# A change to a kernel

A Trainium2 kernel in raw Bass. Each change is traced through the code before it is run; then its result is given, and at the end why.

## The inputs

From the reference program:

~~~python
D_MODEL = 1024
BATCH = 1
SEQ = 512
DEPTH = 1
DEC_BATCH = 8
DEC_SEQ = 8
PAST_LEN = 1024
PAGE_SIZE = 128
HEAD_DIM = 64
N_Q_HEADS = 8
N_KV_HEADS = 2
GQA_GROUP = N_Q_HEADS // N_KV_HEADS
ATTN_WIDTH = N_Q_HEADS * HEAD_DIM
WINDOW = 128
ATTN_BLOCK = WINDOW
ROPE_THETA = 10000.0
N_GMLP_HEADS = 8
GMLP_HEAD_DIM = 64
GMLP_WIDTH = N_GMLP_HEADS * GMLP_HEAD_DIM
CHUNK = 128
MIX_WIDTH = ATTN_WIDTH + GMLP_WIDTH
Q_END = ATTN_WIDTH
K_END = Q_END + N_KV_HEADS * HEAD_DIM
V_END = K_END + N_KV_HEADS * HEAD_DIM
GU_END = V_END + GMLP_WIDTH
IN_WIDTH = GU_END + GMLP_WIDTH
N_MEM = 256
MEM_HEADS = 4
MEM_HEAD_DIM = 64
MEM_WIDTH = MEM_HEADS * MEM_HEAD_DIM
PEER_HEADS = 8
N_KEYS = 128
N_EXPERTS = N_KEYS * N_KEYS
PEER_TOPK = 16
D_KEY = 256
D_HALF = D_KEY // 2
PEER_BLOCK = 128
EPS = 1e-6
NEG_INF = -1e30
kernel_name = 'hymba_swa_sgu_peer_decode_step'
~~~

The reference program's inputs, by name, type and shape:

~~~text
x_prompt: float32 [1, 512, 1024]
x_sample: float32 [8, 8, 1024]
mem_prompt: float32 [1, 256, 1024]
cache_swa_k: float32 [1, 8, 128, 2, 64]
cache_swa_v: float32 [1, 8, 128, 2, 64]
cache_mem_k: float32 [1, 8, 256, 4, 64]
cache_mem_v: float32 [1, 8, 256, 4, 64]
g_mix: float32 [1, 1024]
w_in: float32 [1, 1024, 1792]
attn_sinks: float32 [1, 8]
g_sgu: float32 [1, 8, 64]
w_spatial: float32 [1, 8, 128, 128]
b_spatial: float32 [1, 8, 128]
g_attn_out: float32 [1, 512]
g_gmlp_out: float32 [1, 512]
w_out: float32 [1, 1024, 1024]
g_cross: float32 [1, 1024]
g_mem: float32 [1, 1024]
w_cq: float32 [1, 1024, 256]
w_mk: float32 [1, 1024, 256]
w_mv: float32 [1, 1024, 256]
w_co: float32 [1, 256, 1024]
g_ffn: float32 [1, 1024]
w_peer_q: float32 [1, 1024, 2048]
peer_sub_keys: float32 [1, 8, 2, 128, 128]
peer_u: float32 [1, 16384, 1024]
peer_v: float32 [1, 16384, 1024]
g_final: float32 [1024]
~~~

## The kernel

This version passes the check below. Parts that the changes do not touch are left out, as marked.

~~~python
from contextlib import ExitStack
import numpy as np
import concourse.bass as bass
from concourse import mybir
F32 = mybir.dt.float32
BF16 = mybir.dt.bfloat16
U32 = mybir.dt.uint32
ALU = mybir.AluOpType
ACT = mybir.ActivationFunctionType
AX_X = mybir.AxisListType.X
P = 128
D = 1024
KD = D // P
TILES = 5
NTOK = TILES * P
SAMPLES, SAMPLE_LEN = 8, 8
NS = SAMPLES * SAMPLE_LEN
PAST = 1024
HD = 64
HEADS, KV, GROUP = 8, 2, 4
NMEM = 256
MHEADS = 4
PHEADS, NKEYS, TOPK = 8, 128, 16
EPS = 1e-6
NEG = -1e30
LOWEST = -3.4028235e38
BLOCKS = 4 + 4 * PHEADS
SLOT_PHASES = ((0, (0, 1, 2, 3, 4)), (10, (0, 1, 2, 3, 4, 5)), (30, (0, 1, 2, 3, 4, 5, 7)),
               (140, (0, 1, 2, 3, 4, 5)), (270, tuple(range(9))))
WCO_BACK = 200
ROW = 2 * D
DIAGS = 6
HALF = 64
INW = 1792
CHUNKS = ((0, 512), (512, 768), (768, 1280), (1280, 1792))
ORDER = (1, 0, 2, 3, 4)
W_ORDER = [0, 4, 3, 2, 6, 1, 5, 7]
NTH = [ORDER.index(t) + 1 for t in range(TILES)]
def shape_tables():
# ... lines 40 to 44 left out
    t["eps"] = np.full((P, 1), EPS)
    t["iota"] = np.broadcast_to(np.arange(TOPK), (P, TOPK))
    seq, head, tok = r // 32, (r // 8) % 4, r % 8
    t["headsel"] = (head[:, None] == np.arange(4)[None]) * 1.0
# ... lines 49 to 71 left out
def laid_out(x):
# ... lines 73 to 87 left out
    t["gains"] = np.concatenate(cols + [bias, np.tile(bias[0:8], (16, 1))], axis=1)
# ... lines 89 to 94 left out
def hybrid_step(nc, I, O):
    ctx = ExitStack()
    with ctx:
        def sb(name, n, dt=F32):
            return ctx.enter_context(nc.sbuf_tensor(name, [P, n], dt))
        def sem(name):
            return ctx.enter_context(nc.semaphore(name))
        x_res = sb("x_res", TILES * D)
        A = sb("A", 16384)
        R = sb("R", 30272)
        ident = sb("ident", P)
        band = sb("band", 2 * P)
        eps = sb("eps", 1)
        iota = sb("iota", TOPK)
        headsel = sb("headsel", 4)
        gather = sb("gather", 2 * P)
# ... lines 111 to 116 left out
        ps = ctx.enter_context(nc.psum_tensor("ps", [P, 8 * 512], F32))
        def bank(n, w=512):
            return ps[:, n * 512:n * 512 + w]
        def v3(ap, a):
            return ap.rearrange("p (a b) -> p a b", a=a)
        def xr(t):
            return x_res[:, t * D:(t + 1) * D]
        LO, HI, ALL = slice(0, HALF), slice(HALF, P), slice(0, P)
        BOTH = v3(bank(7), 2)
        NEXT = v3(bank(6), 2)
        def quarter(n):
            return bank(7 - n // 2)[:, n % 2 * 256:(n % 2 + 1) * 256]
        def attn_rows(t):
            return LO if t == 0 else ALL
        def gate_rows(t):
            return HI if t == 0 else ALL
        def width(t):
            return NS if t == 0 else P
# ... lines 135 to 142 left out
        def w_pq(h):
            n = W_ORDER.index(h)
            return v3(A[:, n * ROW:(n + 1) * ROW], KD)
# ... lines 146 to 158 left out
        PROJ = (8192, 12288, 13952, 15616, 8192)
        def q_rows(t):
            return R[:, PROJ[t]:PROJ[t] + 512]
        def k_rows(t):
            return R[:, PROJ[t] + 512:PROJ[t] + 640]
        def v_rows_of(t):
            a = 8832 if t == 0 else 27904 + (t - 1) * P
            return R[:, a:a + P]
        def gu_rows(t):
            a = PROJ[t] + (768 if t in (0, 4) else 640)
            return R[:, a:a + 512]
        def gv_rows(t):
            a = PROJ[t] + (1280 if t in (0, 4) else 1152)
            return R[:, a:a + 512]
# ... lines 173 to 186 left out
        def M(t):
            a = 19456 + (t - 2) * D
            return v3(R[:, a:a + D], KD)
        w_cq2 = v3(R[:, 20480:22528], KD)
        def xn(t):
            a = 22528 + t % 2 * D
            return R[:, a:a + D]
# ... lines 194 to 198 left out
        def tile_T(t):
            return T0 if t == 0 else T1 if t == 1 else M(t)
        def qT_of(t):
            return qT_one if t == 1 else M(t)[:, 0:4]
        def expert_T(t):
            return T0 if t == 0 else T1 if t % 2 else M(2)
        mkT = v3(R[:, 26112:26624], 2)
        OU = R[:, 26624:27136]
# ... lines 207 to 212 left out
        def kT_of(t):
            return kT0 if t == 0 else R[:, 27392 + (t - 1) * P:27392 + t * P]
        def qcT(t):
            a = 27136 if t == 1 else 27392 + (t - 2) * 256
            return v3(R[:, a:a + 256], 2)
# ... lines 218 to 279 left out
        h_std, h_rows, h_tr, h_T = (sem(n) for n in ("h_std", "h_rows", "h_tr", "h_T"))
        n_std, n_rows, n_tr, n_T = (sem(n) for n in ("n_std", "n_rows", "n_tr", "n_T"))
        p_std, p_rows, p_tr, p_T, p_q, p_qo = (sem(n) for n in ("p_std", "p_rows", "p_tr", "p_T", "p_q", "p_qo"))
        wo_done, x1_out = sem("wo_done"), sem("x1_out")
# ... lines 284 to 294 left out
        pq_q, pq_qo, pq_t, pq_to, pq_s, pq_so = (sem(n) for n in ("pq_q", "pq_qo", "pq_t", "pq_to", "pq_s", "pq_so"))
        best_ready, gexp_ready, idx_ready = sem("best_ready"), sem("gexp_ready"), sem("idx_ready")
        landed = [sem(f"landed{i}") for i in range(len(slots))]
        gate_ready = sem("gate_ready")
        u_used, v_used = sem("u_used"), sem("v_used")
        gelu_ready, coef_ready, diag_ready, acc_added = (
            sem(n) for n in ("gelu_ready", "coef_ready", "diag_ready", "acc_added"))
        fin_std, fin_y = sem("fin_std"), sem("fin_y")
        block = ctx.enter_context(nc.Block())
        G_MIX, G_MEM, G_MRG, G_CRS = range(4)
        def chain_of(eng, s):
            state = [0]
            def count(ins):
                ins.then_inc(s, 1)
                state[0] += 1
            def hold():
                eng.wait_ge(s, state[0])
            def chain(ins):
                count(ins)
                hold()
            return chain, count, hold
        def tile_of(b):
            return (b + 4) // 8
        def tile_end(t):
            return TOPK * (8 * t + 4)
        def starts_tile(b):
            return b == 0 or b % 8 == 4
        def slot_table():
            last = {}
            for g in range(BLOCKS * TOPK):
                held = max((p for p in SLOT_PHASES if p[0] <= g), key=lambda p: p[0])[1]
                n = min(held, key=lambda i: (last.get(i, -1), held.index(i)))
                last[n] = g
                yield n
        slot_of = list(slot_table())
        def arrivals(g):
            return 16 * slot_of[:g + 1].count(slot_of[g])
        def held_by(g):
            return max((e for e in range(g) if slot_of[e] == slot_of[g]), default=None)
        PREP_AT = {1: -1, 2: 122, 3: 204, 4: 236}
        QUERY_AT = {1: 5, 2: 134, 3: 212, 4: 244}
        CROSS_AT = {1: 8, 2: 138, 3: 216, 4: 248}
        FFN_AT = {1: 28, 2: 158, 3: 237, 4: 16 * 23 + 2}
        UNIT_AT = (22, 29, 36, 43, 50, 57)
        OUT_AT = (75, 79, 83, 89, 93, 97, 103, 107, 111, 117, 121, 125)
        def query_at(s):
            return (s - 2) * TOPK + (8 if s in (4, 12) else 0)
        def query_steps(g):
            return [(s, g - query_at(s)) for s in range(BLOCKS) if 0 <= g - query_at(s) < 2 * TOPK]
        def units():
            return ((2 + u // 2, u % 2, u, at) for u, at in enumerate(UNIT_AT))
        def heads_in(r):
            return (2 * r, 2 * r + 1, 4 + 2 * r, 5 + 2 * r)
        def out_tile(n):
            return 2 + n % 3 if n < 9 else (2, 3, 4)[n - 9]
        def x1_ready(t):
            return 8 + t
        PIECES = ((LO, LO, 0, 0), (HI, HI, 1, 0), (LO, HI, 0, 1), (HI, LO, 1, 1))
        FINAL_SLOT = {18: 0, 19: 1, 21: 2, 29: 3}
        @block.sync
        def _(sp):
            def load(dst, src, s):
                sp.dma_start(dst, src).then_inc(s, 16)
            load(gains[:, :], I["gains"][:, :], ld_gains)
            for i in range(2):
                k = slice(4 * i, 4 * i + 4)
                load(mem_T[:, k], v3(I["memT"][:, :], KD)[:, k], ld_memT[i])
                load(w_mkv[:, k], v3(I["w_mkv"][:, :], KD)[:, k], ld_wmkv[i])
            def load_xT(t):
                src = I["x_sampleT"] if t == 0 else I["x_promptT"][:, (t - 1) * D:t * D]
                load(tile_T(t), v3(src, KD), ld_xT[t])
            def load_win(c):
                a, b = CHUNKS[c]
                load(w_in[c], v3(I["w_in"][:, KD * a:KD * b], KD), ld_win[c])
            def load_wpq(h):
                n = W_ORDER.index(h)
                load(w_pq(h), v3(I["w_pq"][:, n * ROW:(n + 1) * ROW], KD), ld_wpq[h % 4])
            load_xT(1)
            load_win(0)
            load(eps[:, :], I["tab_eps"][:, :], ld_tab)
            load(xr(1), I["x_prompt"][0, 0:P, :], ld_x[1])
            load(rot, v3(I["tab_rot"][:, :], TILES), ld_rot)
            for c in range(1, 4):
                load_win(c)
            load_xT(0)
            flat = I["x_sample"].rearrange("a b d -> (a b) d")
            load(xr(0)[LO], flat, ld_x[0])
            load(xr(0)[HI], flat, ld_x[0])
# ... lines 383 to 475 left out
        def _(pool):
            def small(dst, src):
                pool.dma_start(dst, src).then_inc(ld_small, 16)
# ... lines 479 to 481 left out
            pool.memset(q_bd, 0.0).then_inc(qbd_zero, 1)
            for b in range(BLOCKS):
                pool.wait_ge(idx_ready, b + 1)
                for k in range(TOPK):
                    g = b * TOPK + k
                    if held_by(g) is not None:
                        pool.wait_ge(v_used, held_by(g) + 1)
# ... lines 489 to 505 left out
        def _(act):
# ... lines 507 to 509 left out
            def mem_norm():
                act.wait_ge(ld_mem, 16)
                for j in range(2):
                    count(act.activation(junk[j], mem_x[:, j, :], ACT.Square, accum_out=ss_m[:, j:j + 1]))
                hold()
                act.activation(ss_m, ss_m, ACT.Sqrt, bias=eps[:, 0:1], scale=1.0 / D).then_inc(m_std, 1)
            def mix_norm(t):
                act.wait_ge(ld_x[t], 16 if t in (1, 2) else 32)
                chain(act.activation(junk[0], xr(t), ACT.Square, accum_out=ss_x[:, t:t + 1]))
                act.activation(ss_x[:, t:t + 1], ss_x[:, t:t + 1], ACT.Sqrt, bias=eps[:, 0:1], scale=1.0 / D)\
                   .then_inc(x_std, 1)
            def mem_out(j):
                act.wait_ge(mkv_done, j + 1)
                act.wait_ge(m_rstd, 1)
                act.activation(mk[:, j, :], bank(4 + j)[:, 0:256], ACT.Copy, scale=rs_m[:, j:j + 1]).then_inc(mkv_out, 1)
                act.activation(mv[:, j, :], bank(4 + j)[:, 256:512], ACT.Copy, scale=rs_m[:, j:j + 1]).then_inc(mkv_out, 1)
            def gates_out(t):
                act.wait_ge(pgu_done, NTH[t])
                if t == ORDER[0]:
                    act.wait_ge(mkv_done, 2)
                act.wait_ge(x_rstd, NTH[t])
                r = gate_rows(t)
                act.activation(gu_rows(t)[r], bank(2)[r], ACT.Gelu, scale=rs_x[r, t:t + 1]).then_inc(gu_out, 1)
# ... lines 533 to 541 left out
            def gating_std(t):
                act.wait_ge(gv_ssq, t + 1)
                r = gate_rows(t)
                act.activation(gv_ss[r], gv_ss[r], ACT.Sqrt, bias=eps[r, 0:1], scale=1.0 / HD).then_inc(gv_std, 1)
            def qkT_evac(t):
                act.wait_ge(qkT_done, t + 1)
                if t == 0:
                    act.activation(kT0, bank(4)[:, 256:256 + NS], ACT.Copy).then_inc(qkT_out, 1)
                    act.activation(qT_s, v3(bank(4)[:, 0:256], 4), ACT.Copy).then_inc(qkT_out, 1)
                else:
                    act.activation(kT_of(t), bank(6)[:, 0:P], ACT.Copy).then_inc(qkT_out, 1)
                    act.activation(qT_of(t), v3(bank(4), 4), ACT.Copy).then_inc(qkT_out, 1)
            def half_norm(t):
                act.wait_ge(sgu_out, t + 1)
                chain(act.activation(gv_rows(t), gu_rows(t), ACT.Square, accum_out=ss_g[:, t:t + 1]))
                act.activation(ss_g[:, t:t + 1], ss_g[:, t:t + 1], ACT.Sqrt, bias=eps[:, 0:1], scale=1.0 / 512)\
                   .then_inc(h_std, 1)
            def row_norm(t, to, done, n_ss):
                r = attn_rows(t)
                chain(act.activation(to[r], xr(t)[r], ACT.Square, accum_out=n_ss[r, t:t + 1]))
                act.activation(n_ss[r, t:t + 1], n_ss[r, t:t + 1], ACT.Sqrt, bias=eps[r, 0:1], scale=1.0 / D)\
                   .then_inc(done, 1)
# ... lines 564 to 636 left out
            act.activation(T0, v3(bank(7), KD), ACT.Copy).then_inc(f_out, 1)
            half_norm(4)
            act.wait_ge(attn_out, 2)
            chain(act.activation(pT_one.rearrange("p a b -> p (a b)")[:, 0:512], o_one, ACT.Square,
                                 accum_out=ss_a[:, 1:2]))
            act.activation(ss_a[:, 1:2], ss_a[:, 1:2], ACT.Sqrt, bias=eps[:, 0:1], scale=1.0 / 512).then_inc(n_std, 1)
            def queries_out(s):
                act.wait_ge(pq_q, s + 1)
                act.activation(q_sb, bank(4)[:, 0:256], ACT.Copy).then_inc(pq_qo, 1)
            def queriesT_out(s):
                act.wait_ge(pq_t, s + 1)
                act.activation(qT_sb, v3(bank(5)[:, 0:256], 2), ACT.Copy).then_inc(pq_to, 1)
            def scores_out(s):
                act.wait_ge(pq_s, s + 1)
                if s > 0:
                    act.wait_ge(best_ready, s)
                act.activation(ss, v3(bank(5)[:, 256:512], 2), ACT.Copy).then_inc(pq_so, 1)
            def gates(s, m):
                act.wait_ge(best_ready, s + 1)
                act.activation(gate[:, m, :], bestv, ACT.Exp, bias=negtop, accum_out=esum).then_inc(gexp_ready, 1)
            queries_out(0)
            queriesT_out(0)
            scores_out(0)
            act.wait_ge(gvn_out, TILES)
            act.activation(mv_l, mv, ACT.Copy).then_inc(mv_moved, 1)
            gates(0, 0)
            def prep(t, step):
                if step == 0:
                    act.wait_ge(*((x1_out, 2) if t == 1 else (o_add, x1_ready(t))))
                    if t == 2:
                        act.wait_ge(u_used, 4 * TOPK)
                    if t > 2:
                        act.wait_ge(l_pv, t)
                    to = xn(1) if t == 1 else xn(0) if t == 2 else U_s.rearrange("p a b -> p (a b)")
                    row_norm(t, to, p_std, ss_c)
                elif step == 3:
                    act.wait_ge(p_q, t + 1)
                    act.activation(qcT(t), v3(bank(0 if t == 2 else 2)[:, 0:256], 2), ACT.Copy).then_inc(p_qo, 1)
            act.wait_ge(sgu_out, TILES)
            prep(1, 0)
            queries_out(1)
            queriesT_out(1)
            scores_out(1)
            def ffn(t, part):
                if part == 0:
                    act.wait_ge(l_add, 2 * t)
                    if t >= 2:
                        act.wait_ge(u_used, tile_end(t - 2))
                    row_norm(t, xn(t), f_std, ss_f)
                elif part in (5, 8):
                    h = (part - 5) // 3
                    act.wait_ge(f_tr, 2 * t + h)
                    act.activation(expert_T(t)[:, 4 * h:4 * h + 4, :], v3(bank(6), 4), ACT.Copy).then_inc(f_out, 1)
            def cross(t, step):
                if step == 4:
                    act.wait_ge(l_max, t + 1)
                    for i in range(MHEADS):
                        src = (BOTH if i < 2 else NEXT)[:, i % 2, :]
                        ins = act.activation(U_s[:, i, :], src, ACT.Exp, bias=nmx[:, i:i + 1], scale=0.125,
                                             accum_out=rs[:, i:i + 1])
                    ins.then_inc(l_exp, 1)
                elif step == 8:
                    act.wait_ge(l_pT, t + 1)
                    act.activation(U_p[:, 0:4, :], v3(bank(7), 4), ACT.Copy).then_inc(l_pTo, 1)
                    act.activation(U_p[:, 4:8, :], v3(bank(6), 4), ACT.Copy)\
                       .then_inc(l_pTo, 1)
                elif step == 15:
                    act.wait_ge(l_oT, t + 1)
                    act.activation(oT_l, BOTH[:, :, 0:P], ACT.Copy).then_inc(l_oTo, 1)
            def unit(t, r, u, step):
                if step == 4:
                    act.wait_ge(a_max, u + 1)
                    for i in range(4):
                        act.activation(U_s[:, i, :], U_s[:, i, :], ACT.Exp, bias=nmx[:, 4 + i:5 + i],
                                       accum_out=rs[:, 4 + i:5 + i])
                    act.activation(es[:, 4:8], es[:, 4:8], ACT.Exp).then_inc(a_exp, 1)
                elif step == 8:
                    act.wait_ge(a_pT, u + 1)
                    act.wait_ge(*((a_pv, u) if u > 0 else (l_pv, 2)))
                    act.activation(U_p[:, 0:4, :], v3(bank(7), 4), ACT.Copy).then_inc(a_pTo, 1)
                    act.activation(U_p[:, 4:8, :], v3(bank(6), 4), ACT.Copy)\
                       .then_inc(a_pTo, 1)
                elif step == 13 and r == 1:
                    act.wait_ge(a_o, 2 * (t - 1))
                    chain(act.activation(U_p[:, 0:4, :], v3(OU, 4), ACT.Square, accum_out=ss_a[:, t:t + 1]))
                    act.activation(ss_a[:, t:t + 1], ss_a[:, t:t + 1], ACT.Sqrt, bias=eps[:, 0:1], scale=1.0 / 512)\
                       .then_inc(n_std, 1)
            def diagonal(b, k):
                g = b * TOPK + k
                col = slice(k, k + 1)
                act.wait_ge(u_used, g + 1)
                act.activation(hgelu[:, b % 2, col], hdot[:, b % 2, col], ACT.Gelu).then_inc(gelu_ready, 1)
                if k == 0:
                    act.wait_ge(gate_ready, b + 1)
                act.wait_ge(gelu_ready, g + 1)
                act.activation(coef[:, b % 2, col], gate[:, b % 4, col], ACT.Copy, scale=hgelu[:, b % 2, col])\
                   .then_inc(coef_ready, 1)
                if g >= DIAGS:
                    act.wait_ge(v_used, g - DIAGS + 1)
                act.wait_ge(coef_ready, g + 1)
                act.activation(diag[:, g % DIAGS, :], fold[:, 0:HALF], ACT.Copy, scale=coef[:, b % 2, col])\
                   .then_inc(diag_ready, 1)
            def final(t):
                act.wait_ge(acc_added, t + 1)
                spare = expert_T(1 if t == 3 else 2)
                chain(act.activation(spare, v3(xr(t), KD), ACT.Square, accum_out=stat[:, 64 + t:65 + t]))
                act.activation(stat[:, 64 + t:65 + t], stat[:, 64 + t:65 + t], ACT.Sqrt, bias=eps[:, 0:1],
                               scale=1.0 / D).then_inc(fin_std, 1)
            act.wait_ge(ld_ffn, 32)
            for b in range(BLOCKS):
                for k in range(TOPK):
                    g = b * TOPK + k
                    for n, step in query_steps(g):
                        if step == 9 and n > 1:
                            queries_out(n)
                        if step == 11 and n > 1:
                            queriesT_out(n)
                        if step == 13 and n > 1:
                            scores_out(n)
                        if step == 21:
                            gates(n, n % 4)
                    if k == 9 and b in FINAL_SLOT:
                        final(FINAL_SLOT[b])
                    diagonal(b, k)
                    for t, at in CROSS_AT.items():
                        cross(t, g - at)
                    for t, r, u, at in units():
                        unit(t, r, u, g - at)
                    for t in PREP_AT:
                        if g == PREP_AT[t]:
                            prep(t, 0)
                        if g == QUERY_AT[t] + 2 + (t > 1):
                            prep(t, 3)
                    for t, at in FFN_AT.items():
                        ffn(t, g - at)
            final(TILES - 1)
        @block.vector
        def _(dve):
            chain, _, _ = chain_of(dve, chain_v)
            def gains_of(g, a, b, w):
                return gains[:, g * KD + a:g * KD + b].unsqueeze(2).broadcast_to([P, b - a, w])
            def sample_sinks():
                dve.wait_ge(ld_small, 32)
                dve.wait_ge(ld_late, 80)
                for kv in range(KV):
                    ins = dve.tensor_tensor(tmp[:, kv * 4:kv * 4 + 4], sinks[:, kv * 4:kv * 4 + 4], headsel[:, :],
                                            ALU.mult)
                chain(ins)
                chain(dve.tensor_reduce(sinks_s[:, :], v3(tmp[:, 0:8], 2), AX_X, ALU.add))
            def mask_gating():
                dve.wait_ge(ld_gating, 16 * 19)
                dve.wait_ge(x_std, 3)
                dve.tensor_tensor(wsp, wsp, triu.unsqueeze(1).broadcast_to([P, HEADS, P]), ALU.mult)
                for h in range(HEADS):
                    ins = dve.tensor_tensor(w_smp[:, h, :].rearrange("p (b r) -> p b r", b=16),
                                            blocks.rearrange("p (b r) -> p b r", b=16),
                                            w8[:, h, :].unsqueeze(1).broadcast_to([P, 16, 8]), ALU.mult)
                ins.then_inc(w_masked, 1)
            def gained(x, g, w):
                return dve.tensor_tensor(x, x, gains_of(g, 0, KD, w), ALU.mult)
# ... lines 797 to 806 left out
                def ang(a, b, heads):
                    return rot[rows, t, a:b].unsqueeze(1).broadcast_to([nr, heads, b - a])
# ... lines 809 to 822 left out
            def mix_gain(t):
                dve.wait_ge(ld_xT[t], 16 if t < 3 else 32)
                gained(tile_T(t), G_MIX, width(t)).then_inc(xg_ready, 1)
            def mix_scale(t):
                dve.wait_ge(x_std, NTH[t])
                dve.reciprocal(rs_x[:, t:t + 1], ss_x[:, t:t + 1]).then_inc(x_rstd, 1)
                dve.wait_ge(x_rstd, NTH[t])
                chain(dve.tensor_scalar(rot[:, t, :], rot[:, t, :], rs_x[:, t:t + 1], None, ALU.mult))
            def queries_out(t):
                dve.wait_ge(pq_done, NTH[t])
                if t == TILES - 1:
                    dve.wait_ge(p_rows, 1)
                rope(bank(0), q_rows(t), t, HEADS).then_inc(q_out, 1)
                dve.wait_ge(q_out, NTH[t])
# ... lines 837 to 845 left out
            def gating_squares(t):
                r = gate_rows(t)
                gv = gv_rows(t)[r].rearrange("p (h d) -> p h d", d=HD)
                dve.wait_ge(gv_out, NTH[t])
                chain(dve.tensor_tensor(t3[r], gv, gv, ALU.mult))
                dve.tensor_reduce(gv_ss[r], t3[r], AX_X, ALU.add).then_inc(gv_ssq, 1)
                dve.wait_ge(gv_ssq, t + 1)
# ... lines 853 to 870 left out
            def half_rows(t):
                dve.wait_ge(h_std, t)
                chain(dve.reciprocal(rs_g[:, t:t + 1], ss_g[:, t:t + 1]))
                dve.tensor_scalar(gu_rows(t), gu_rows(t), rs_g[:, t:t + 1], None, ALU.mult).then_inc(h_rows, 1)
            def half_take(t):
                dve.wait_ge(h_tr, t)
                q = 3 if t == TILES - 1 else 5
                dve.tensor_tensor(tile_T(t)[:, 4:8], v3(bank(q), 4), gains_of(G_MRG, 4, 8, P), ALU.mult).then_inc(h_T, 1)
            def scale_rows(dst, src, rows, n_rs, n_ss, std, n, done):
                dve.wait_ge(std, n)
                chain(dve.reciprocal(n_rs[rows], n_ss[rows]))
                return dve.tensor_scalar(dst[rows], src[rows], n_rs[rows], None, ALU.mult).then_inc(done, 1)
# ... lines 883 to 885 left out
            dve.wait_ge(mkv_done, 2)
            queries_out(1)
            mix_gain(0)
            keys_out(1)
# ... lines 890 to 893 left out
            mix_scale(2)
            queries_out(0)
            keys_out(0)
            sample_sinks()
            mask_gating()
            gating_squares(0)
            queries_out(2)
            dve.wait_ge(qkT_out, 2)
            for bg in range(2):
# ... lines 903 to 934 left out
            gating_squares(2)
            queries_out(3)
            mix_gain(4)
            dve.wait_ge(pv_done, 1)
# ... lines 939 to 956 left out
            dve.tensor_tensor(T0[:, 4:8], v3(bank(5), KD)[:, 4:8], gains_of(G_MRG, 4, 8, NS), ALU.mult).then_inc(p_T, 1)
            queries_out(4)
            gated(2)
            half_rows(2)
            def add_halves(done, out):
                dve.wait_ge(done, 1)
                for c, rows in enumerate((LO, HI)):
                    to = xr(0)[LO, c * 512:(c + 1) * 512]
                    ins = dve.tensor_tensor(to, to, bank(7)[rows], ALU.add)
                ins.then_inc(out, 1)
# ... lines 967 to 1007 left out
            def ffn(t):
                dve.wait_ge(f_std, t + 1)
                r = attn_rows(t)
                chain(dve.reciprocal(rs_f[r, t:t + 1], ss_f[r, t:t + 1]))
                for to in (LO, HI) if t == 0 else (ALL,):
                    ins = dve.scalar_tensor_tensor(xn(t)[to], xr(t)[r], rs_f[r, t:t + 1], g_ffn[r], ALU.mult, ALU.mult)
                ins.then_inc(xn_ready, 1)
# ... lines 1015 to 1024 left out
            def attn_scaled(t, rows):
                dve.wait_ge(n_std, t)
                chain(dve.reciprocal(rs_a[:, t:t + 1], ss_a[:, t:t + 1]))
                dve.tensor_scalar(rows, rows, rs_a[:, t:t + 1], None, ALU.mult).then_inc(n_rows, 1)
            def attn_take(t):
                dve.wait_ge(n_tr, t)
                dve.tensor_tensor(tile_T(t)[:, 0:4], v3(bank(1 if t == 1 else 6), 4), gains_of(G_MRG, 0, 4, P),
                                  ALU.mult).then_inc(n_T, 1)
            dve.wait_ge(attn_out, 2)
            attn_scaled(1, o_one)
            half_take(4)
            attn_take(1)
            def top16(values, vals, inds):
                chain(dve.max(vals[:, 0:8], values))
                chain(dve.max_index(inds[:, 0:8], vals[:, 0:8], values))
                chain(dve.match_replace(values, vals[:, 0:8], values, LOWEST))
                chain(dve.max(vals[:, 8:16], values))
                return dve.max_index(inds[:, 8:16], vals[:, 8:16], values)
            def top_keys(s, c):
                if c == 0:
                    dve.wait_ge(pq_so, s + 1)
                chain(top16(ss[:, c, :], topv[:, c, :], topi[:, c, :]))
            def best_pairs(s):
                if s > 0:
                    dve.wait_ge(gexp_ready, s)
                    dve.wait_ge(idx_ready, s)
                c3 = cand.rearrange("p (a b) -> p a b", a=TOPK)
                chain(dve.tensor_tensor(c3, topv[:, 0, :].unsqueeze(2).broadcast_to([P, TOPK, TOPK]),
                                        topv[:, 1, :].unsqueeze(1).broadcast_to([P, TOPK, TOPK]), ALU.add))
                chain(top16(cand, bestv, besti))
                dve.tensor_scalar(negtop, bestv[:, 0:1], -1.0, None, ALU.mult).then_inc(best_ready, 1)
            def experts_of(s, m):
                dve.tensor_scalar(parts[:, 0, :], besti, 4, None, ALU.logical_shift_right)
                chain(dve.tensor_scalar(parts[:, 1, :], besti, 15, None, ALU.bitwise_and))
                hot = onehot.rearrange("p (a b) -> p a b", b=TOPK)
                chain(dve.tensor_tensor(hot, parts.rearrange("p c k -> p (c k)").unsqueeze(2)
                                        .broadcast_to([P, 2 * TOPK, TOPK]),
                                        iota[:, :].unsqueeze(1).broadcast_to([P, 2 * TOPK, TOPK]), ALU.is_equal))
                hot4 = onehot.rearrange("p (c a b) -> p c a b", c=2, b=TOPK)
                for c in range(2):
                    ins = dve.tensor_tensor(hot4[:, c], hot4[:, c],
                                            topi[:, c, :].unsqueeze(1).broadcast_to([P, TOPK, TOPK]), ALU.mult)
                chain(ins)
                chain(dve.tensor_reduce(chosen.rearrange("p c k -> p (c k)"), hot, AX_X, ALU.add))
                if s >= 4:
                    last = (s - 4) * TOPK + TOPK - 1
                    dve.wait_ge(landed[slot_of[last]], arrivals(last))
                dve.scalar_tensor_tensor(idx[:, m, :], chosen[:, 0, :], float(NKEYS), chosen[:, 1, :],
                                         ALU.mult, ALU.add).then_inc(idx_ready, 1)
            def finish_gates(s, m):
                dve.wait_ge(gexp_ready, s + 1)
                chain(dve.reciprocal(rsum, esum))
                dve.tensor_scalar(gate[:, m, :], gate[:, m, :], rsum, None, ALU.mult).then_inc(gate_ready, 1)
            for c in range(2):
                top_keys(0, c)
            dve.wait_ge(mv_moved, 1)
            dve.wait_ge(mem_stored, 16 * 4)
            best_pairs(0)
            experts_of(0, 0)
            finish_gates(0, 0)
            dve.wait_ge(wo_done, 3)
            dve.tensor_tensor(xr(1), xr(1), ps[:, 1024:2048], ALU.add).then_inc(x1_out, 1)
            def prep_rows(t):
                if t == 1:
                    dve.wait_ge(x1_out, 2)
                xs = xn(1) if t == 1 else xn(0) if t == 2 else U_s.rearrange("p a b -> p (a b)")
                scale_rows(xs, xr(t), ALL, rs_c[:, t:t + 1], ss_c[:, t:t + 1], p_std, t + 2, p_rows)
            def prep_take(t):
                dve.wait_ge(p_tr, t + 2)
                dst = T1 if t == 1 else M(2) if t == 2 else U_p
                src = ps[:, 0:1024] if t == 2 else ps[:, 1024:2048]
                dve.tensor_tensor(dst, v3(src, KD), gains_of(G_CRS, 0, KD, P), ALU.mult).then_inc(p_T, 1)
# ... lines 1097 to 1118 left out
            def unit(t, r, u, step):
# ... lines 1120 to 1141 left out
                elif step == 12:
                    dve.wait_ge(a_pv, u + 1)
                    if t > 2 and r == 0:
                        dve.wait_ge(n_tr, t - 1)
                    if u == 0:
                        dve.wait_ge(l_wo, 2)
                    for i in range(2):
                        ins = dve.tensor_tensor(OU[:, hs[2 * i] * HD:(hs[2 * i] + 2) * HD].rearrange("p (h d) -> p h d", d=HD),
                                                v3(bank(7)[:, i * P:(i + 1) * P], 2),
                                                rden[:, 4 + 2 * i:6 + 2 * i].unsqueeze(2).broadcast_to([P, 2, HD]), ALU.mult)
                    ins.then_inc(a_o, 1)
                elif step == 15 and r == 1:
                    attn_scaled(t, OU)
                elif step == 20 and r == 1:
                    attn_take(t)
            def out_add(n):
                t, q = out_tile(n), n // 3
                dve.wait_ge(o_mm, n + 1)
                part = xr(t)[:, q * 256:(q + 1) * 256]
                dve.tensor_tensor(part, part, bank(7 - n % 2)[:, 0:256], ALU.add).then_inc(o_add, 1)
            def add_acc(t):
                dve.wait_ge(v_used, tile_end(t))
                for n, (tokens, rows, q, c) in enumerate(PIECES):
                    to = xr(t)[LO if t == 0 else tokens, c * 512:(c + 1) * 512]
                    ins = dve.tensor_tensor(to, to, bank(2 * (t % 2) + q)[rows], ALU.add)
                    if t == 0 and n in (0, 2):
                        chain(ins)
                ins.then_inc(acc_added, 1)
            def final(t):
                dve.wait_ge(ld_ffn, 48)
                dve.wait_ge(fin_std, t + 1)
                c = stat[:, 72 + t:73 + t]
                chain(dve.reciprocal(c, stat[:, 64 + t:65 + t]))
                dve.scalar_tensor_tensor(xr(t), xr(t), c, g_fin, ALU.mult, ALU.mult).then_inc(fin_y, 1)
            for b in range(BLOCKS):
                t = tile_of(b)
                if starts_tile(b):
                    dve.wait_ge(xn_ready, t + 1)
                for k in range(TOPK):
                    g = b * TOPK + k
                    dve.wait_ge(landed[slot_of[g]], arrivals(g))
                    if g >= 2 * TOPK:
                        dve.wait_ge(gelu_ready, g - 2 * TOPK + 1)
                    u = u_rows[slot_of[g]]
                    dve.tensor_tensor_reduce(u, u, xn(t), 1.0, 0.0, ALU.mult, ALU.add, hdot[:, b % 2, k:k + 1]).then_inc(u_used, 1)
                    for n, step in query_steps(g):
                        if n == 1 and step in (16, 17):
                            top_keys(1, step - 16)
                        if n > 1 and step in (14, 15):
                            top_keys(n, step - 14)
                        if step == 18:
                            best_pairs(n)
                        if step == 20:
                            experts_of(n, n % 4)
                        if step == 23:
                            finish_gates(n, n % 4)
                    if k == 3 and b > 0 and starts_tile(b):
                        add_acc(t - 1)
                    if k == 12 and b in FINAL_SLOT:
                        final(FINAL_SLOT[b])
                    for t2, at in CROSS_AT.items():
                        cross(t2, g - at)
                    for t2, r, n, at in units():
                        unit(t2, r, n, g - at)
                    for n, at in enumerate(OUT_AT):
                        if g == at + 3:
                            out_add(n)
                    for t2, at in PREP_AT.items():
                        if g == at + (2 if t2 > 1 else 1):
                            prep_rows(t2)
                        if g == at + (6 if t2 > 1 else 5):
                            prep_take(t2)
                    for t2, at in FFN_AT.items():
                        if g == at + 2:
                            ffn(t2)
            add_acc(TILES - 1)
            final(TILES - 1)
        @block.tensor
        def _(pe):
            def product(out, lhs, rhs, n=KD):
                for k in range(n):
                    ins = pe.matmul(out, lhs(k), rhs(k), start=(k == 0), stop=(k == n - 1))
                return ins
            for j in range(2):
                for k in range(KD):
                    if j == 0 and k % 4 == 0:
                        pe.wait_ge(ld_wmkv[k // 4], 16)
                        pe.wait_ge(mg_ready, k // 4 + 1)
# ... lines 1230 to 1296 left out
            def sample_probs_T():
                pe.wait_ge(sc_exp, 1)
                for j in range(4):
                    pe.transpose(bank(7)[:, j * P:(j + 1) * P], s_smp[:, j, 0:P], ident[:, :])
                    ins = pe.transpose(bank(5)[0:NS, j * P:(j + 1) * P], s_smp[:, j, P:P + NS], ident[:, :])
                ins.then_inc(pT_done, 1)
# ... lines 1303 to 1316 left out
            def sample_rows():
                pe.wait_ge(so_exp, 1)
                for kv in range(KV):
                    for bg in range(2):
                        ins = pe.matmul(bank(7)[LO, kv * 256:(kv + 1) * 256], v3(gather[:, :], 2)[:, bg, 0:NS],
                                        o_exp[:, kv * 2 + bg, :], start=(bg == 0), stop=(bg == 1))
                ins.then_inc(so_done, 1)
            def sample_T(rows, done, split):
                for k in range(KD):
                    r, q = (HI, 5) if split and k >= 4 else (LO, 7)
                    ins = pe.transpose(bank(q)[:, k * NS:(k + 1) * NS], rows[r, k * P:(k + 1) * P], ident[r, r])
                ins.then_inc(done, 1)
            def halves_beside(lhs, rhs, n):
                for k in range(n):
                    for c, rows in enumerate((LO, HI)):
                        ins = pe.matmul(bank(7)[rows], lhs(k), rhs(k, c), start=(k == 0), stop=(k == n - 1))
                return ins
# ... lines 1334 to 1464 left out
            def heads_of(s):
                return (s, s + 4) if s < 4 else ((s + 4) % 8,)
            def q_mm(s, first=0, end=None):
                t = tile_of(s)
                if first == 0:
                    pe.wait_ge(f_out, 2 * t + 1)
                    if s > 0:
                        pe.wait_ge(pq_qo, s)
                    if s < 4:
                        pe.wait_ge(ld_wpq[s], 32)
                steps = [(j, h, k) for k in range(KD) for j, h in enumerate(heads_of(s))]
                for j, h, k in steps[first:end]:
                    rows = ALL if t > 0 else (LO, HI)[j]
                    ins = pe.matmul(bank(4)[rows, 0:256], expert_T(t)[:, k, :], w_pq(h)[:, k, :],
                                    start=(k == 0), stop=(k == KD - 1))
                if end is None or end == len(steps):
                    ins.then_inc(pq_q, 1)
            def q_T(s):
                pe.wait_ge(pq_qo, s + 1)
                if s > 0:
                    pe.wait_ge(pq_so, s)
                for j in range(2):
                    ins = pe.transpose(bank(5)[:, j * P:(j + 1) * P], q_sb[:, j * P:(j + 1) * P], ident[:, :])
                ins.then_inc(pq_t, 1)
            def scores(s):
                pe.wait_ge(pq_to, s + 1)
                if s > 0:
                    pe.wait_ge(pq_so, s)
                hs = heads_of(s)
                for j, h in enumerate(hs):
                    r = slice(0, P) if len(hs) == 1 else slice(j * NS, (j + 1) * NS)
                    for c in range(2):
                        ins = pe.matmul(bank(5)[r, 256 + c * P:256 + (c + 1) * P], qT_sb[:, c, r],
                                        skT[:, (2 * h + c) * P:(2 * h + c + 1) * P], start=True, stop=True)
                ins.then_inc(pq_s, 1)
            def attn_T(t, rows, out):
                pe.wait_ge(n_rows, t)
                for k in range(4):
                    ins = pe.transpose(out[:, k * P:(k + 1) * P], rows[:, k * P:(k + 1) * P], ident[:, :])
                ins.then_inc(n_tr, 1)
            q_mm(0)
            half_T(4)
            pe.wait_ge(h_T, 3)
            q_T(0)
            attn_T(1, o_one, bank(1))
            pe.wait_ge(sgu_out, TILES)
            pe.wait_ge(ld_sk, 16)
            scores(0)
            pe.wait_ge(n_T, 1)
            pe.wait_ge(h_T, 4)
            for c in range(2):
                product(bank(2 + c), lambda k: T1[:, k, :], lambda k: w_out[:, 2 * c:2 * c + 2, k, :]).then_inc(wo_done, 1)
            q_mm(1)
            q_T(1)
            scores(1)
            def prep(t, step):
                if step == 0:
                    pe.wait_ge(p_rows, t + 2)
                    if t == 1:
                        pe.wait_ge(x1_out, 2)
                    elif t == 2:
                        pe.wait_ge(acc_added, 1)
                    else:
                        pe.wait_ge(p_qo, t - 1)
                        pe.wait_ge(acc_added, 2)
                    xs = xn(1) if t == 1 else xn(0) if t == 2 else U_s.rearrange("p a b -> p (a b)")
                    for k in range(KD):
                        a = (0 if t == 2 else 1024) + k * P
                        ins = pe.transpose(ps[:, a:a + P], xs[:, k * P:(k + 1) * P], ident[:, :])
                    ins.then_inc(p_tr, 1)
                else:
                    c = step - 1
                    if c == 0:
                        pe.wait_ge(p_T, t + 2)
                        if t == 2:
                            pe.wait_ge(ld_wcq, 32)
                    w = w_cq if t == 1 else w_cq2
                    xT = T1 if t == 1 else M(2) if t == 2 else U_p
                    out = bank(0 if t == 2 else 2)[:, c * P:(c + 1) * P]
                    ins = product(out, lambda k: w[:, k, c * P:(c + 1) * P], lambda k: xT[:, k, :])
                    if c == 1:
                        ins.then_inc(p_q, 1)
            def ffn(t, part):
                if part in (3, 6):
                    h = (part - 3) // 3
                    pe.wait_ge(xn_ready, t + 1)
                    pe.wait_ge(l_add, 2 * t)
                    if t == 1 and h == 0:
                        pe.wait_ge(a_pTo, 2)
                    if h == 1:
                        pe.wait_ge(f_out, 2 * t)
                    for k in range(4):
                        ins = pe.transpose(bank(6)[:, k * P:(k + 1) * P], xn(t)[:, (4 * h + k) * P:(4 * h + k + 1) * P],
                                           ident[:, :])
                    ins.then_inc(f_tr, 1)
# ... lines 1560 to 1598 left out
            def unit(t, r, u, step):
                keys = slice(27392 + (t - 2) * P, 27392 + t * P)
                if step == 0:
                    if u == 0:
                        pe.wait_ge(p_qo, 1)
                        pe.wait_ge(qkT_out, 2 * TILES)
                    else:
                        pe.wait_ge(a_sc, u)
                    for j in range(2):
                        for rows, q in ((LO, 2), (HI, 3)):
                            ins = pe.matmul(bank(q)[:, j * 256:(j + 1) * 256], qT_of(t)[rows, 2 * r + j, :], R[rows, keys], start=True, stop=True)
                    ins.then_inc(a_qk, 1)
                elif step == 6:
                    pe.wait_ge(a_exp, u + 1)
                    if u == 0:
                        pe.wait_ge(l_add, 2)
                    else:
                        pe.wait_ge(a_o, u)
                    if u == 1:
                        pe.wait_ge(f_out, 3)
                    if r == 1:
                        pe.wait_ge(n_T, t - 1)
                    for i in range(8):
                        ins = pe.transpose(quarter(i // 2)[:, i % 2 * P:(i % 2 + 1) * P],
                                           U_s[:, i // 2, (i % 2) * P:(i % 2 + 1) * P], ident[:, :])
                    ins.then_inc(a_pT, 1)
                elif step == 9:
                    pe.wait_ge(a_pTo, 2 * u + 2)
                    for i in range(4):
                        for c in range(2):
                            ins = pe.matmul(bank(7)[:, i * HD:(i + 1) * HD], U_p[:, 2 * i + c, :],
                                            v_rows_of(t - 1 + c)[:, (i // 2) * HD:(i // 2 + 1) * HD], start=(c == 0),
                                            stop=(c == 1))
                    ins.then_inc(a_pv, 1)
                elif step == 17 and r == 1:
                    pe.wait_ge(a_pTo, 2 * min(u + 2, 6))
                    attn_T(t, OU, bank(6))
            def out_piece(n):
                t, q = out_tile(n), n // 3
                pe.wait_ge(ld_wout, 32 + 16 * (q + 1))
                pe.wait_ge(n_T, t)
                if n >= 2:
                    pe.wait_ge(o_add, n - 1)
                product(bank(7 - n % 2)[:, 0:256], lambda k: M(t)[:, k, :], lambda k: w_piece[:, k, :]).then_inc(o_mm, 1)
            def expert(b, k):
                g, t = b * TOPK + k, tile_of(b)
                first, last = starts_tile(b) and k == 0, g + 1 == tile_end(t)
                if first and t >= 2:
                    pe.wait_ge(acc_added, t - 1)
                if first and t == 1:
                    pe.wait_ge(a_sc, 6)
                if first and t == 2:
                    pe.wait_ge(p_qo, 2)
                if first and t == 3:
                    pe.wait_ge(p_qo, 4)
                pe.wait_ge(diag_ready, g + 1)
                for tokens, rows, q, c in PIECES:
                    ins = pe.matmul(bank(2 * (t % 2) + q)[rows], diag[tokens, g % DIAGS, :],
                                    v_rows[slot_of[g]][tokens, c * 512:(c + 1) * 512], start=first, stop=last)
                ins.then_inc(v_used, 1)
            pe.wait_ge(attn_out, 2)
            for b in range(BLOCKS):
                for k in range(TOPK):
                    g = b * TOPK + k
                    for t, r, u, at in units():
                        if g > at:
                            unit(t, r, u, g - at)
                    for t, r, u, at in units():
                        if g == at:
                            unit(t, r, u, 0)
                    for n, at in enumerate(OUT_AT):
                        if g == at:
                            out_piece(n)
                    for t in PREP_AT:
                        if g == PREP_AT[t] + (3 if t > 1 else 2):
                            prep(t, 0)
                        for c in range(2):
                            if g == QUERY_AT[t] + c:
                                prep(t, 1 + c)
                    for t, at in CROSS_AT.items():
                        cross(t, g - at)
                    for t, at in FFN_AT.items():
                        ffn(t, g - at)
                    expert(b, k)
                    for n, step in query_steps(g):
                        if n > 1 and step < KD:
                            w = len(heads_of(n))
                            q_mm(n, w * step, w * step + w)
                        if n > 1 and step == 9:
                            q_T(n)
                        if n > 1 and step == 11:
                            scores(n)
_INS = ['x_prompt', 'x_sample', 'mem_prompt', 'cache_swa_k', 'cache_swa_v', 'cache_mem_v', 'attn_sinks', 'g_sgu',
        'w_co', 'g_ffn', 'g_final']
_OUTS = {"y_p": (1, 512, D), "y_s": (8, 8, D), "swa_k_p": (1, 1, P, KV, HD), "swa_v_p": (1, 1, P, KV, HD),
         "mem_k": (1, 1, NMEM, MHEADS, HD), "mem_v": (1, 1, NMEM, MHEADS, HD),
         "swa_k_s": (1, 8, P, KV, HD), "swa_v_s": (1, 8, P, KV, HD), "sgu_v": (1, 8, 8, HEADS, HD)}
def kernel(**inputs):
    import concourse.bacc as _bacc
    from concourse.bass_utils import run_bass_kernel_spmd as _run
    nc = _bacc.Bacc("TRN2", target_bir_lowering=False, num_devices=1)
    arrays, I, O = {}, {}, {}
    for name in _INS:
        a = np.ascontiguousarray(inputs[name])
        arrays[f"in_{name}"] = a
        I[name] = nc.dram_tensor(f"in_{name}", a.shape, F32, kind="ExternalInput").ap()
    for name, a in laid_out({k: np.asarray(v) for k, v in inputs.items()}).items():
        arrays[f"in_{name}"] = a
        I[name] = nc.dram_tensor(f"in_{name}", a.shape, F32, kind="ExternalInput").ap()
    for name, a in shape_tables().items():
        arrays[f"tab_{name}"] = a
        I["tab_" + name] = nc.dram_tensor(f"tab_{name}", a.shape, F32, kind="ExternalInput").ap()
    for name, shape in _OUTS.items():
        O[name] = nc.dram_tensor(f"out_{name}", shape, F32, kind="ExternalOutput").ap()
    hybrid_step(nc, I, O)
    r = _run(nc, [arrays], core_ids=[0])
    return tuple(r.results[0][f"out_{name}"] for name in _OUTS)
~~~

## The check

Each version is built for the chip and then run in the instruction-level simulator with its race detector on. The run must end, and the outputs must be finite and agree with the reference within bounds. A version can fail by a data race, a semaphore race, a deadlock, NaN or inf, wrong values, a read of memory that it has not written, or a refusal by the build. The simulator fills memory that was never written with NaN and refuses most reads of bytes that still belong to an earlier tile.

## Change 1, to the kernel above

~~~diff
--- before.py
+++ after.py
@@ -331,16 +331,16 @@
             return 16 * slot_of[:g + 1].count(slot_of[g])
         def held_by(g):
             return max((e for e in range(g) if slot_of[e] == slot_of[g]), default=None)
-        PREP_AT = {1: -1, 2: 122, 3: 204, 4: 236}
-        QUERY_AT = {1: 5, 2: 134, 3: 212, 4: 244}
-        CROSS_AT = {1: 8, 2: 138, 3: 216, 4: 248}
-        FFN_AT = {1: 28, 2: 158, 3: 237, 4: 16 * 23 + 2}
-        UNIT_AT = (22, 29, 36, 43, 50, 57)
+        PREP_AT = {1: 0, 2: 122, 3: 204, 4: 236}
+        QUERY_AT = {1: 6, 2: 134, 3: 212, 4: 244}
+        CROSS_AT = {1: 9, 2: 138, 3: 216, 4: 248}
+        FFN_AT = {1: 29, 2: 158, 3: 237, 4: 16 * 23 + 2}
+        UNIT_AT = (20, 27, 34, 42, 49, 57)
         OUT_AT = (75, 79, 83, 89, 93, 97, 103, 107, 111, 117, 121, 125)
         def query_at(s):
-            return (s - 2) * TOPK + (8 if s in (4, 12) else 0)
+            return (s - 2) * TOPK + (8 if s in (2, 3, 4, 12) else 0)
         def query_steps(g):
-            return [(s, g - query_at(s)) for s in range(BLOCKS) if 0 <= g - query_at(s) < 2 * TOPK]
+            return [(s, g - query_at(s)) for s in range(2, BLOCKS) if 0 <= g - query_at(s) < 2 * TOPK]
         def units():
             return ((2 + u // 2, u % 2, u, at) for u, at in enumerate(UNIT_AT))
         def heads_in(r):
@@ -673,10 +673,6 @@
                     act.wait_ge(p_q, t + 1)
                     act.activation(qcT(t), v3(bank(0 if t == 2 else 2)[:, 0:256], 2), ACT.Copy).then_inc(p_qo, 1)
             act.wait_ge(sgu_out, TILES)
-            prep(1, 0)
-            queries_out(1)
-            queriesT_out(1)
-            scores_out(1)
             def ffn(t, part):
                 if part == 0:
                     act.wait_ge(l_add, 2 * t)
@@ -746,12 +742,20 @@
             for b in range(BLOCKS):
                 for k in range(TOPK):
                     g = b * TOPK + k
+                    if g == 3:
+                        queries_out(1)
+                    if g == 5:
+                        queriesT_out(1)
+                    if g == 7:
+                        scores_out(1)
+                    if g == 13:
+                        gates(1, 1)
                     for n, step in query_steps(g):
-                        if step == 9 and n > 1:
+                        if step == 9:
                             queries_out(n)
-                        if step == 11 and n > 1:
+                        if step == 11:
                             queriesT_out(n)
-                        if step == 13 and n > 1:
+                        if step == 13:
                             scores_out(n)
                         if step == 21:
                             gates(n, n % 4)
@@ -1184,10 +1188,16 @@
                         dve.wait_ge(gelu_ready, g - 2 * TOPK + 1)
                     u = u_rows[slot_of[g]]
                     dve.tensor_tensor_reduce(u, u, xn(t), 1.0, 0.0, ALU.mult, ALU.add, hdot[:, b % 2, k:k + 1]).then_inc(u_used, 1)
+                    if g in (8, 9):
+                        top_keys(1, g - 8)
+                    if g == 10:
+                        best_pairs(1)
+                    if g == 11:
+                        experts_of(1, 1)
+                    if g == 14:
+                        finish_gates(1, 1)
                     for n, step in query_steps(g):
-                        if n == 1 and step in (16, 17):
-                            top_keys(1, step - 16)
-                        if n > 1 and step in (14, 15):
+                        if step in (14, 15):
                             top_keys(n, step - 14)
                         if step == 18:
                             best_pairs(n)
@@ -1514,9 +1524,6 @@
             pe.wait_ge(h_T, 4)
             for c in range(2):
                 product(bank(2 + c), lambda k: T1[:, k, :], lambda k: w_out[:, 2 * c:2 * c + 2, k, :]).then_inc(wo_done, 1)
-            q_mm(1)
-            q_T(1)
-            scores(1)
             def prep(t, step):
                 if step == 0:
                     pe.wait_ge(p_rows, t + 2)
@@ -1680,13 +1687,19 @@
                     for t, at in FFN_AT.items():
                         ffn(t, g - at)
                     expert(b, k)
+                    if g in (0, 1):
+                        q_mm(1, 8 * g, 8 * g + 8)
+                    if g == 3:
+                        q_T(1)
+                    if g == 5:
+                        scores(1)
                     for n, step in query_steps(g):
-                        if n > 1 and step < KD:
+                        if step < KD:
                             w = len(heads_of(n))
                             q_mm(n, w * step, w * step + w)
-                        if n > 1 and step == 9:
+                        if step == 9:
                             q_T(n)
-                        if n > 1 and step == 11:
+                        if step == 11:
                             scores(n)
 _INS = ['x_prompt', 'x_sample', 'mem_prompt', 'cache_swa_k', 'cache_swa_v', 'cache_mem_v', 'attn_sinks', 'g_sgu',
         'w_co', 'g_ffn', 'g_final']
~~~

### Trace

1. The diff, in order.
   - `PREP_AT`/`QUERY_AT`/`CROSS_AT`/`FFN_AT` for tile 1 go -1/5/8/28 to 0/6/9/29.
   - `UNIT_AT` goes (22,29,36,43,50,57) to (20,27,34,42,49,57), touching banks 2, 3, 6, 7 and U_s, U_p, OU.
   - `query_at` adds 8 for s = 2 and 3, and `query_steps` starts at s = 2.
   - ACT: the pre-loop `prep(1, 0)` and head-1 copies go. The copies and `gates(1, 1)` move to g = 3, 5, 7, 13.
   - DVE: head 1's `top_keys`, `best_pairs`, `experts_of`, `finish_gates` move to g = 8, 9, 10, 11, 14.
   - PE: `q_mm(1)`, `q_T(1)`, `scores(1)` move behind experts 0/1, 3 and 5 (banks 4 and 5).

2. Query tables. Old s = 1 gave `query_at` = -16, hence `top_keys` at g = 0, 1. The new starts are s = 2: 8, s = 3: 24, s = 4: 40, s = 5: 48. Finishing steps (+23) fall at 31, 47, 63 and 71, and blocks 2, 3, 4, 5 start at 32, 48, 64, 80. Every gate is finished before its block. s = 4 runs `experts_of` at 60 and s = 5 first writes topv/topi at 62, so those buffers do not interleave.

3. Does head 1 form a cycle among PE, ACT and DVE?
   - PE issues `q_mm(1, 0, 8)` at g = 0 and `q_mm(1, 8, 16)` at g = 1. `heads_of(1)` is (1, 5), so there are 16 steps and the second call raises pq_q to 2.
   - ACT at g = 3 waits `pq_q` 2. PE needs diag_ready 2 to get there, and ACT gave that at g = 1.
   - PE `q_T(1)` follows expert 3, which needs diag_ready 4. ACT gives that after its copy at g = 3, then waits pq_t 2 only at g = 5.
   - `scores(1)` follows expert 5, and ACT reads the result at g = 7. DVE waits pq_so 2 at g = 8, best_ready 2 comes at g = 10, ACT gates at 13, DVE finishes at 14.
   - Block 1 wants idx_ready 2 (given at g = 11) and gate_ready 2 (given at g = 14) by g = 16. No cycle.

4. Can `scores_out(2)` overwrite ss while head 1 is being searched? It is step 13, g = 21, and waits `best_ready` 2, which DVE raises after both `top_keys(1, ...)` calls. Each is chained, so their accesses to ss have completed. Bank 5 is guarded by `pe.wait_ge(pq_so, s)` in `q_T` and `scores`. Ordered.

5. Tile 1 preparation. ACT normalises into xn(1) at g = 0, DVE scales at g = 1 after p_std 3, PE transposes into banks 2 and 3 at g = 2 after p_rows 3, and DVE takes T1 at g = 5 after p_tr 3. PE projects at g = 6 and 7, and ACT copies at g = 8. T1's earlier PE reads ended before DVE's `wo_done` 3. The shift keeps these links.

6. Is bank 2 free when unit 0 writes it at PE g = 20? The last tile-1 read of bank 2 shown is ACT's qcT copy at g = 8. PE's expert 19 waited diag_ready 20, which ACT raises much later in its FIFO order than that copy. That settles the printed reader.

7. Unit 0's step 6 is now at PE g = 26 (was 28), with `pe.wait_ge(l_add, 2)`. It falls at cross step 17, where it used to fall at step 20. ACT's `oT_l` copy is cross step 15. The PE output products and the DVE adds of `cross` are left out, so whether this wait can be met in place is not determined here.

8. Unit 1 has `if u == 1: pe.wait_ge(f_out, 3)` at step 6. The new start is 27, so PE reaches it at g = 33. Which increment makes f_out equal 3?
   - The sample tile's T0 copy gives one: `act.activation(T0, v3(bank(7), KD), ACT.Copy).then_inc(f_out, 1)`, and `q_mm(0)` waits for 1.
   - Tile 1's ACT `ffn` parts 5 and 8 give one each, so 2 and then 3.
   - The counts agree with the guards. PE's second half waits `f_out, 2 * t` = 2 so that bank 6 is read before it is rewritten, and `q_mm` for tile 1 waits 2*1+1 = 3.
   - The f_tr waits `2 * t + h` = 2 and 3 match the same numbering.
   So 3 means that both halves have been copied.

9. When are those halves issued? FFN_AT[1] is 29.
   - PE `ffn(1, 3)` is at g = 32 and raises f_tr to 2.
   - ACT part 5 is at g = 34 and raises f_out to 2.
   - PE `ffn(1, 6)` is at g = 35 and raises f_tr to 3.
   - ACT part 8 is at g = 37, waits f_tr 3 and raises f_out to 3.
   PE's own wait is at g = 33, two trips before its g = 35 transposes. PE cannot pass g = 33 until f_out is 3, and f_out 3 needs f_tr 3, which only PE at g = 35 produces.

10. Could another order break the cycle? TensorE issues its stream in program order. The Trainium skill's TensorE page limits reordering to LDWEIGHTS pulled ahead, with matmuls kept in program order, and a semaphore wait in front holds what follows. No other printed line increments f_tr or f_out for tile 1's second half. The old numbers had PE `ffn(1, 6)` at 28+6 = 34 and the wait at 29+6 = 35, so the order was right. The change moves the producer to 35 and the consumer to 33.

11. How far do the others get? ACT reaches part 5 at g = 34: its diagonal wants v_used 29, and PE has issued experts through 32. It can also copy the first half, because PE issued it at g = 32. It then stops by part 8 at the latest, DVE and Pool run out of expert slots or results, and every stream waits.

12. Remaining places. Unit 2 at 34, unit 3 at 42, unit 4 at 49 and unit 5 at 57 keep at least seven trips between units. Unit 0's step 8 on ACT waits `l_pv` 2 before writing U_p. The finding in step 9 comes before any of the later ones matter.

13. Weighing. Step 9 is a cycle certain on every schedule: PE waits on f_out 3 ahead of its own second ffn transposes. Step 7 may hold a similar stall earlier, in lines not shown, and would give the same kind of failure. No race was found in the printed lines before g = 33. The forecast is that the run will stop with PE waiting for ever.

Verdict before the run: it deadlocks (chance of passing: 3 in 100).

### Result

The version deadlocked.

~~~text
DeadlockException: Deadlock detected!
simulate(): machine quiescent with 8 timeline(s) still parked — deadlock:
  Core 0: PE waits for ACT, ACT waits for PE.
  Core 0: PE is stuck at I-12507 (EventSemaphore, just before kernel.py:1629): f_out (Sem221) is 2 and must be >= 3. ACT I-3051 (Activation, kernel.py:685) would add 1, but comes 18 instructions after I-3021, where ACT is stuck; 6 more instructions would add to it.
  Core 0: ACT is stuck at I-3021 (Activation, kernel.py:648): pq_t (Sem225) is 3 and must be >= 4. PE I-12524 (Matmult, kernel.py:1497) would add 1, but comes 15 instructions after I-12507, where PE is stuck; 32 more instructions would add to it.
  Core 0: PL is stuck at I-367 (RegisterMove, just before kernel.py:502): v_used (Sem243) is 33 and must be >= 34. PE I-12520 (Matmult, kernel.py:1663) would add 1, but comes 12 instructions after I-12507, where PE is stuck; 542 more instructions would add to it.
  Core 0: DVE is stuck at I-7962 (EventSemaphore, just before kernel.py:1132): a_qk (Sem209) is 2 and must be >= 3. PE I-12529 (Matmult, kernel.py:1616) would add 1, but comes 19 instructions after I-12507, where PE is stuck; 3 more instructions would add to it.
  Core 0: SP is stuck at I-169 (EventSemaphore, just before kernel.py:357): a_pv (Sem215) is 1 and must be >= 6. PE I-12561 (Matmult, kernel.py:1636) would add 1, but comes 45 instructions after I-12507, where PE is stuck; 4 more instructions would add to it.
~~~

## Trying a fix

Steps 8 and 9 already found this. The message's f_out (Sem221), 2 where 3 is needed, is PE's wait for unit 1 at trip 33, ahead of `ffn(1, 6)` at trip 35. FFN_AT[1] must be below UNIT_AT[1], with units still seven trips apart and unit 5 at 57.

~~~diff
--- before.py
+++ after.py
@@ -335,6 +335,6 @@
         QUERY_AT = {1: 6, 2: 134, 3: 212, 4: 244}
         CROSS_AT = {1: 9, 2: 138, 3: 216, 4: 248}
-        FFN_AT = {1: 29, 2: 158, 3: 237, 4: 16 * 23 + 2}
-        UNIT_AT = (20, 27, 34, 42, 49, 57)
+        FFN_AT = {1: 27, 2: 158, 3: 237, 4: 16 * 23 + 2}
+        UNIT_AT = (20, 28, 35, 42, 49, 57)
         OUT_AT = (75, 79, 83, 89, 93, 97, 103, 107, 111, 117, 121, 125)
         def query_at(s):
~~~

PE issues the second ffn transposes at trip 33 and waits for f_out 3 at trip 34; ACT copies at trip 35, after PE's `q_T(3)` at 33. Gaps between units become 8, 7, 7, 7, 8. The risk is tile 1's residual add in left-out `cross` lines: DVE must make it before `ffn(1)` at trip 29, cross step 20. That is likely, since PE already passed l_add 2. A race hidden behind the stall is also possible. Chance of passing: 77 in 100.

The patched version passed the check.

The run confirms that the reordered table removes the cycle and that tile 1's add in left-out `cross` lines, at which the forecast guessed, is made in time; it was not run on a chip. The patch cures the fault and adds no wait. It gives up one trip of the earlier start of units 1 and 2. "unit 5 at 57" is not needed against this cycle: it keeps `attn_take(4)` at trip 77, ahead of `out_piece(1)`, whose `pe.wait_ge(n_T, t)` does not cover that read of bank 6.

## Why change 1 failed

The deciding rule comes from the code: a wait must not precede, on one queue, an instruction that its increment depends on. TensorE's LDWEIGHTS pull-ahead, as the Trainium skill's TensorE page gives it, does not move matmuls. Before the change only the offsets protected these lines: 28 + 6 came before 29 + 6. The same semaphore cycle would hang a chip (not run).

The trace in hindsight. The forecast was right, and steps 8 to 10 decided it; they hold. Step 11 says only that ACT stops "by part 8 at the latest"; the message puts the stop earlier, in `queriesT_out(3)` at g = 35, a further edge back to the same PE wait. Step 7 rested on left-out lines of `cross`, and its doubt is settled: PE got past unit 0's `pe.wait_ge(l_add, 2)`, since it is stuck in unit 1. Step 6 closes only the printed reader of bank 2; the deadlocked run said little about later trips, and the pass of the patched version covers them for its own offsets.

To carry over. When start offsets in a software-pipelined schedule are moved, recompute for each cross-stage wait the trip at which it is issued and the trip at which the same engine issues the work its increment depends on, following the chain through the other engines.
